# A change to a kernel

A Trainium2 kernel in Tile for eight cores. Each change is traced through the code before it is run; then its result is given, and at the end why.

## The inputs

From the reference program:

~~~python
D_MODEL = 1024
BATCH = 1
SEQ = 512
DEPTH = 2
GRID_W = 64
CTX_LEN = 256
EPS = 1e-6
POOL_WINDOWS = (2, 4, 8, 16)
POOL_GROUPS = 4
POOL_GROUP_DIM = D_MODEL // 16
POOL_WIDTH = POOL_GROUPS * POOL_GROUP_DIM
SGU_CHUNK = 128
SGU_HEADS = 4
SGU_HEAD_DIM = D_MODEL // 16
SGU_WIDTH = SGU_HEADS * SGU_HEAD_DIM
NA_HEAD_DIM = 64
NA_HEADS = D_MODEL // 128
NA_WIDTH = NA_HEADS * NA_HEAD_DIM
NA_KH = 8
NA_KW = 16
ROPE_THETA = 10000.0
N_BRANCH = 3
D_FF = 4 * D_MODEL
P_END = POOL_WIDTH
U_END = P_END + SGU_WIDTH
VS_END = U_END + SGU_WIDTH
Q_END = VS_END + NA_WIDTH
K_END = Q_END + NA_WIDTH
V_END = K_END + NA_WIDTH
PROJ_COLS = V_END + N_BRANCH * D_MODEL
SPLIT_POINTS = (P_END, U_END, VS_END, Q_END, K_END, V_END)
kernel_name = 'hybrid_pool_sgu_natten_diffusion_block'
_drawn_inputs = setup_float32
def setup_float32(seed: int = 0) -> dict:
    key = jax.random.key(0)
    ks = jax.random.split(key, 21)
    D = D_MODEL
    def nrm(k, shape, scale):
        return jax.random.normal(k, shape, jnp.float32) * scale
    return {
        'x': nrm(ks[0], (BATCH, SEQ, D), 1.0),
        'c': nrm(ks[1], (BATCH, D), 1.0),
        'ctx': nrm(ks[2], (BATCH, CTX_LEN, D), 1.0),
        'c_ctx': nrm(ks[3], (D,), 1.0),
        'norm1_g': 1.0 + nrm(ks[4], (DEPTH, D), 0.05),
        'norm2_g': 1.0 + nrm(ks[5], (DEPTH, D), 0.05),
        'w_mod': nrm(ks[6], (DEPTH, D, 6 * D), 0.5 * D ** -0.5),
        'b_mod': nrm(ks[7], (DEPTH, 6 * D), 0.02),
        'w_in': nrm(ks[8], (DEPTH, D, PROJ_COLS), D ** -0.5),
        'w_pool': nrm(ks[9], (DEPTH, POOL_GROUPS, POOL_GROUP_DIM, POOL_GROUP_DIM), POOL_GROUP_DIM ** -0.5),
        'pool_scale': 1.0 + nrm(ks[10], (DEPTH, POOL_WIDTH), 0.1),
        'sgu_w': nrm(ks[11], (DEPTH, SGU_HEADS, SGU_CHUNK, SGU_CHUNK), SGU_CHUNK ** -0.5),
        'sgu_b': 1.0 + nrm(ks[12], (DEPTH, SGU_HEADS, SGU_CHUNK), 0.1),
        'na_rpb': nrm(ks[13], (DEPTH, NA_HEADS, 2 * NA_KH - 1, 2 * NA_KW - 1), 0.5),
        'w_pool_out': nrm(ks[14], (DEPTH, POOL_WIDTH, D), POOL_WIDTH ** -0.5),
        'w_sgu_out': nrm(ks[15], (DEPTH, SGU_WIDTH, D), SGU_WIDTH ** -0.5),
        'w_attn_out': nrm(ks[16], (DEPTH, NA_WIDTH, D), NA_WIDTH ** -0.5),
        'w_o': nrm(ks[17], (DEPTH, D, D), D ** -0.5),
        'w_ff1': nrm(ks[18], (DEPTH, D, D_FF), D ** -0.5),
        'w_ff2': nrm(ks[19], (DEPTH, D_FF, D), D_FF ** -0.5),
        'final_g': 1.0 + nrm(ks[20], (D,), 0.05),
    }
def setup_float32(seed=0):
    import zlib
    import numpy as np
    out = dict(_drawn_inputs(seed))
    spreads = {}
    factors = {'ctx': 27.12, 'pool_scale': 2.698, 'na_rpb': 6.982, 'c_ctx': 8.0}
    for name, (base, spread) in spreads.items():
        noise = np.random.default_rng([zlib.crc32(name.encode()), seed]).standard_normal(out[name].shape)
        drawn = base * np.exp(spread * noise) if base else spread * noise
        out[name] = jnp.asarray(drawn.astype(out[name].dtype))
    for name, factor in factors.items():
        out[name] = (out[name] * factor).astype(out[name].dtype)
    return out
def setup_inputs():
    return {k: jnp.asarray(v).astype(jnp.bfloat16) for k, v in setup_float32(0).items()}
~~~

## The kernel

This version passes the check below. Parts that the changes do not touch are left out, as marked.

~~~python
import numpy as np
import ml_dtypes
from concourse import mybir, bass
BF = mybir.dt.bfloat16
F32 = mybir.dt.float32
F32R = mybir.dt.float32r
ALU = mybir.AluOpType
ACTF = mybir.ActivationFunctionType
AX = mybir.AxisListType
R8 = ("core_a", "core_b", "hbm")
R4 = ("core_a", "core_b")
GROUPS = [list(range(8))]
EPS = 1e-6
NEG = -1e30
C0 = (0, 8, 24, 32)
W0 = (0, 64, 192, 256)
ORDER = np.arange(512).reshape(8, 8, 8).transpose(1, 0, 2).reshape(512)
def input_shard_spec():
    return {
        "c": (None, R8),
        "c_ctx": (R8,),
        "w_mod": (None, R8, None),
# ... lines 23 to 34 left out
def _pool_matrix(L, w):
    m = np.zeros((L, L), np.float32)
    for t in range(L):
        lo, hi = max(t - w // 2, 0), min(t + (w - w // 2), L)
        m[lo:hi, t] = 1.0 / (hi - lo)
        m[t, t] -= 1.0
    return m
# ... lines 42 to 55 left out
    ident = np.eye(128, dtype=np.float32)
# ... lines 57 to 80 left out
def kernel(tc, ins, outs):
    nc = tc.nc
    out = outs[0]
    K = {k: nc.inline_tensor(v, name="cst_" + k) for k, v in _constants().items()}
    rpb_dram = nc.dram_tensor("rpb_pad", (2, 512), BF, kind="Internal")
    from contextlib import ExitStack
    with ExitStack() as ctx:
# ... lines 88 to 93 left out
        def T(shape, dt, name):
            return sb.tile(shape, dt, name=name)
        def mm(n=512, dt=F32, p=128):
            return ps.tile([p, n], dt, name="mm")
        CH = ("C", "A", "B")
        mats = T([128, 3, 128], BF, "mats")
        ident, anti, perm = mats[:, 0, :], mats[:, 1, :], mats[:, 2, :]
# ... lines 101 to 104 left out
        wmod, wqk, wnat, wg = [None, None], [None, None], [None, None], [None, None]
# ... lines 106 to 130 left out
        def load_mod(l, q, j0=0, j1=6):
            if j0 == 0:
                wmod[l] = sh1.tile([128, 6144], BF, name="wmod")
            q(out=wmod[l][:, 1024 * j0:1024 * j1], in_=ins["w_mod"][l][:, 1024 * j0:1024 * j1])
# ... lines 135 to 153 left out
        def load_win(l, out=None):
            w = ins["w_in"][l].rearrange("(k p) c -> p k c", p=128)
            q, p = (ld, pid) if l == 0 else (ld2, pida)
            def alloc():
                wqk[l] = sh1.tile([128, 8, 128], BF, name="wqk")
                wnat[l] = sh1.tile([128, 8, 192], BF, name="wnat")
            def piece(t, a, b, c0):
                return lambda: q(out=t[l][:, :, a:b], in_=w[:, :, bass.ds(c0, b - a)])
            todo = [lambda: (alloc(), piece(wqk, 0, 64, p * 64 + 768)()), piece(wqk, 64, 128, p * 64 + 1280),
                    piece(wnat, 0, 64, p * 64 + 1792), piece(wnat, 64, 96, p * 32 + 512),
                    piece(wnat, 96, 128, p * 32 + 256), piece(wnat, 128, 192, (p // 2) * 64)]
            if l == 0:
                todo.insert(2, lambda: load_x(0))
                for f in todo:
                    f()
            else:
                bulk.extend(todo)
        def load_gate(l, b, q, p):
            w = ins["w_in"][l].rearrange("(k p) c -> p k c", p=128)
            if b == 0:
                wg[l] = sh1.tile([128, 8, 3, 128], BF, name="wg")
            q(out=wg[l][:, :, b, :], in_=w[:, :, bass.ds(p * 128 + 2304 + b * 1024, 128)])
        def load_x(i):
            for hb in range(4 * i, 4 * i + 4):
                ld(out=xf["AB"[i]][64 * (hb % 2):64 * (hb % 2) + 64, (hb // 2) % 2, :], in_=xs[hb % 2][:, :, hb // 2])
# ... lines 179 to 199 left out
        def later(f):
            bulk.append(f)
        def dma(n=1):
            for _ in range(n):
                bulk.pop(0)()
        def later_mod(l, j):
            later(lambda: load_mod(l, ld2, j, j + 1))
        def later_merge(l):
            for w, nm, n in ((wpo, "w_pool_out", 2), (wso, "w_sgu_out", 2), (wao, "w_attn_out", 4), (wo, "w_o", 8)):
                later(lambda w=w, nm=nm, n=n: ld2(out=w[l][:], in_=ins[nm][l].rearrange("(q s) n -> q s n", s=n)))
        def later_ff(l):
            for i in range(4):
                later(lambda i=i: ld2(out=wf1[l][:, 2 * i:2 * i + 2, :],
                                      in_=ins["w_ff1"][l].rearrange("(k p) n -> p k n", p=128)[:, 2 * i:2 * i + 2, :]))
            for i in range(4):
                later(lambda i=i: ld2(out=wf2[l][:, i, :], in_=ins["w_ff2"][l][128 * i:128 * i + 128, :]))
# ... lines 216 to 230 left out
        onesb = T([128, 1], BF, "onesb")
# ... lines 232 to 235 left out
        def xbuf(shape, dt, name):
            t = T(shape, dt, name)
            xbufs.append(t)
            return t
        st_all, aT, aF = {}, {}, {}
# ... lines 241 to 245 left out
        for X in CH:
# ... lines 247 to 256 left out
        with tc.collective(replica_groups=GROUPS, shared_outs=[t[:] for t in xbufs], sems=53) as cc:
            nsem = [0]
            def send(dst, src, **pat):
                s = cc.sems[nsem[0]]
                nsem[0] += 1
                inc = cc.remote_dma_broadcast_einops(dst, src, remote_sem=s, **pat)
                cc.wait_inc(s, inc, acquire=[dst])
            def stream(X):
                return 1 if X == "C" else 0
            def off(X):
                return 256 if X == "B" else 0
# ... lines 268 to 276 left out
            def warm(n):
                if n:
                    p = mm(n=256)
                    for i in range(2 * n):
                        nc.tensor.matmul(p[:], warmt[:, 0:128], warmt[:], start=True, stop=True)
            M, G, shb, own, Gown, gh = {}, {}, {}, {}, {}, {}
            for l in range(2):
                M[l] = T([128, 48, 2], F32, f"M{l}")
            def mod_send(l, key, j0, j1):
                n = 16 * (j1 - j0)
                mp = mm(n=n)
                for i in range(8 * (j1 - j0)):
                    g = 8 * j0 + i
                    nc.tensor.matmul(mp[:, 2 * i:2 * i + 2], wmod[l][:, g * 128:(g + 1) * 128], sc2[:], start=True, stop=True)
                ml = T([128, n], F32, f"ml{key}")
                nc.vector.tensor_copy(ml[:], mp[:])
                send(mod_all[key][:], ml[:], repeat="R p f -> S p R f")
            def mod_recv(l, key, j0, j1):
                m = M[l][:, 8 * j0:8 * j1, :]
                nc.vector.tensor_reduce(m.rearrange("p g s -> p (g s)"), mod_all[key][:].rearrange("p r f -> p f r"),
                                        axis=AX.X, op=ALU.add)
                nc.vector.tensor_tensor(m, m, bcol[:, 48 * l + 8 * j0:48 * l + 8 * j1].unsqueeze(2).broadcast_to(
                    (128, 8 * (j1 - j0), 2)), ALU.add)
                for w, (j, v0) in ((1, (1, 0)), (2, (4, 16))):
                    if j0 <= j < j1:
                        G[l, w] = T([128, 8, 2], F32, f"G{l}{w}")
                        gn = vcol[:, v0 + 8 * l:v0 + 8 * l + 8].unsqueeze(2).broadcast_to((128, 8, 2))
                        nc.vector.scalar_tensor_tensor(G[l, w][:], M[l][:, 8 * j:8 * j + 8, :], 1.0, gn, ALU.add, ALU.mult)
            def pick(dst, src, n):
                t = wk.tile([128, 12, 8], F32, name="pick")
                nc.vector.tensor_tensor(t[:, 0:n, :], src, oh[:].unsqueeze(1).broadcast_to((128, n, 8)), ALU.mult)
                nc.vector.tensor_reduce(dst, t[:, 0:n, :], axis=AX.X, op=ALU.add)
            def mod_own(l):
                own[l] = T([128, 2, 6], F32, f"own{l}")
                t = wk.tile([128, 2, 6, 8], F32, name="pick")
# ... lines 312 to 327 left out
            def vectors():
                vT = pst.tile([128, 40 + 96], BF, name="tp")
                nc.tensor.transpose(vT[:, 0:40], vrow[:], ident[0:40, 0:40])
                nc.tensor.transpose(vT[:, 40:136], bmrow[:], ident[0:96, 0:96])
                nc.vector.tensor_copy(vcol[:], vT[:, 0:40])
                nc.vector.tensor_copy(bcol[:], vT[:, 40:136])
            xn, x0 = {}, {}
            def x_stat(X):
                x0[X] = T([128, 4], F32, f"x0{X}")
                jk = wk.tile([128, 1024], BF, name="junk", tag="u")
                nc.scalar.activation(jk[:], xf[X][:, 0, :], ACTF.Square, accum_out=x0[X][:, 0:1])
                jk = wk.tile([128, 1024], BF, name="junk", tag="u")
                nc.vector.tensor_tensor_reduce(jk[:], xf[X][:, 1, :], xf[X][:, 1, :], 1.0, 0.0, ALU.mult,
                                               ALU.add, x0[X][:, 1:2])
            def x_rstd(X):
                nc.vector.tensor_scalar(x0[X][:, 0:2], x0[X][:, 0:2], 1.0 / 1024, EPS, ALU.mult, ALU.add)
                nc.gpsimd.tensor_tensor(x0[X][:, 2:4], x0[X][:, 0:2], mhalf[:, 0:2], ALU.pow)
            xl = T([128, 8], F32, "xl")
            def xl_stat():
                so = T([128, 4], F32, "xlo")
                for t in range(2):
                    jk = wk.tile([128, 128], BF, name="junk2", tag="nrm")
                    nc.vector.tensor_tensor_reduce(jk[:], x_sb[:, 2 + t, :], x_sb[:, 2 + t, :], 1.0, 0.0, ALU.mult,
                                                   ALU.add, so[:, t:t + 1])
                for t in range(2, 4):
                    jk = wk.tile([128, 128], BF, name="junk3", tag="nrm3")
                    nc.scalar.activation(jk[:], x_sb[:, 2 + t, :], ACTF.Square, accum_out=so[:, t:t + 1])
                send(stx[:], so[:], repeat="R p t -> S p R t")
            def xl_rstd():
                nc.vector.tensor_reduce(xl[:, 0:4], stx[:].rearrange("p r t -> p t r"), axis=AX.X, op=ALU.add)
                nc.vector.tensor_scalar(xl[:, 0:4], xl[:, 0:4], 1.0 / 1024, EPS, ALU.mult, ALU.add)
                nc.gpsimd.tensor_tensor(xl[:, 4:8], xl[:, 0:4], mhalf[:, 0:4], ALU.pow)
            def x_norm(X):
                xn[X] = wk.tile([128, 2, 1024], BF, name="xn", tag="fs")
                for i in range(2):
                    r = x0["C"][:, 2 + i:3 + i] if X == "C" else xl[:, 4 + 2 * "AB".index(X) + i:5 + 2 * "AB".index(X) + i]
                    nc.vector.tensor_scalar(xn[X][:, i, :], xf[X][:, i, :], r, None, ALU.mult)
            xtp = {}
            def x_t(X, k4):
                tp = pst.tile([128, 4, 256], BF, name="tp")
                for kk in range(4):
                    for i in range(2):
                        nc.tensor.transpose(tp[:, kk, i * 128:(i + 1) * 128],
                                            xn[X][:, i, (4 * k4 + kk) * 128:(4 * k4 + kk + 1) * 128], ident)
                xtp[X, k4] = tp
            def x_ev(X, k4, a=0, b=4):
                s = stream(X)
                tp = xtp[X, k4]
                for kk in range(a, b):
                    k = 4 * k4 + kk
                    if k4:
                        nc.scalar.activation(aT[X][:, k, :], tp[:, kk, :], ACTF.Identity,
                                             bias=M[0][:, k, s:s + 1], scale=G[0, 1][:, k, s:s + 1])
                    else:
                        nc.vector.tensor_scalar(aT[X][:, k, :], tp[:, kk, :], G[0, 1][:, k, s:s + 1],
                                                M[0][:, k, s:s + 1], ALU.mult, ALU.add)
            hT = {X: T([128, 256], F32, f"h{X}") for X in CH}
            def residual(X):
                tp = pst.tile([128, 256], BF, name="tp")
                for i in range(2):
                    nc.tensor.transpose(tp[:, i * 128:(i + 1) * 128], x_sb[:, 2 * "CAB".index(X) + i, :], ident)
                nc.vector.tensor_copy(hT[X][:], tp[:])
            rs = {X: T([128, 2], F32R, f"rs{X}") for X in CH}
            rsF = {X: T([128, 2], F32, f"rsF{X}") for X in "AB"}
            rb = {X: T([128, 256], F32, f"rb{X}") for X in CH}
            sqs = {}
            def h_send(l, w, X):
                s = stream(X)
                a = wk.tile([128, 256], BF, name="amod")
                g = vown[:, 4:5] if l == 2 else Gown[l, w][:, s:s + 1]
                nc.vector.tensor_scalar(a[:], hT[X][:], g, None, ALU.mult)
                sq = wk.tile([128, 256], BF, name="sq")
                nc.scalar.activation(sq[:], hT[X][:], ACTF.Square)
                send((aT if (l, w) == (1, 1) else aF)[X][:], a[:], repeat="R p t -> S p R t")
                sqs[X] = sq
            def stat_send(l, w, X):
                sq = sqs[X]
                sp = mm(n=2)
                for j in range(2):
                    nc.tensor.matmul(sp[:, j:j + 1], sq[:, j * 128:(j + 1) * 128], onesb[:], start=True, stop=True)
                st = wk.tile([128, 2], F32, name="stats")
                nc.vector.tensor_scalar(st[:], sp[:], 1.0 / 1024, EPS / 8, ALU.mult, ALU.add)
                send(st_all[l, w, X][:], st[:], repeat="R p t -> S p R t")
            def rstd_a(l, w, X):
                ms = wk.tile([128, 2], F32, name="ms")
                nc.vector.tensor_reduce(ms[:], st_all[l, w, X][:].rearrange("p r t -> p t r"), axis=AX.X, op=ALU.add)
                nc.gpsimd.tensor_tensor((rsF if l == 2 else rs)[X][:], ms[:], mhalf[:, 0:2], ALU.pow)
            def rstd_b(X):
                p = mm(n=256)
                for j in range(2):
                    nc.tensor.matmul(p[:, j * 128:(j + 1) * 128], rs[X][:, j:j + 1].broadcast_to((128, 128)), identf[:],
                                     start=True, stop=True)
                nc.scalar.copy(rb[X][:], p[:])
            bqk, bg, brow, bf = {}, {}, {}, {}
            def win_bias(l):
# ... lines 423 to 431 left out
                for s, n in ((0, 192), (1, 64)):
# ... lines 433 to 436 left out
                    nc.scalar.copy(brow[l, s][:], rp[:])
            def ffn_bias(l):
                bp = mm(n=8)
                for m in range(4):
                    for k in range(8):
                        nc.tensor.matmul(bp[:, 2 * m:2 * m + 2], wf1[l][:, k, m * 128:(m + 1) * 128], shb[l, 2][:, k, :],
                                         start=(k == 0), stop=(k == 7))
                bf[l] = T([128, 4, 2], F32, f"bf{l}")
                nc.vector.tensor_copy(bf[l][:].rearrange("p m s -> p (m s)"), bp[:])
# ... lines 446 to 459 left out
            def tiles(s):
                return [("C", 0), ("C", 1)] if s == "C" else [("A", 0), ("A", 1), ("B", 0), ("B", 1)]
            qs, qkp = {}, {}
            def win_qk(l, X):
                qk = mm(n=256)
                for k in range(8):
                    nc.tensor.matmul(qk[:], wqk[l][:, k, :], aT[X][:, k, :], start=(k == 0), stop=(k == 7))
                qkp[X] = qk
            def qk_ev(l, X):
                qk = qkp[X]
                if X == "C":
                    if l == 0:
                        nc.scalar.activation(d["qcT"][:], qk[0:64, :], ACTF.Copy, scale=0.125)
                        nc.vector.tensor_copy(d["kcT"][:], qk[64:128, :])
                    else:
                        nc.vector.tensor_tensor(d["kcT"][:], qk[64:128, :], rb[X][64:128, :], ALU.mult)
                        nc.vector.tensor_scalar(d["kcT"][:], d["kcT"][:], bkc[:], None, ALU.add)
                    return
                o = off(X)
                q_sb = wk.tile([128, 256], BF, name="q_sb")
                if l == 0:
                    nc.scalar.copy(q_sb[:], qk[:])
                else:
                    nc.vector.tensor_tensor(q_sb[:], qk[:], rb[X][:], ALU.mult)
                    nc.vector.tensor_scalar(q_sb[:], q_sb[:], bqk[l][:, 0:1], None, ALU.add)
                qs[X] = q_sb
            def rope_r(X):
                rot = mm(n=256)
                nc.tensor.matmul(rot[:], perm, qs[X][:], start=True, stop=True)
                qs["r" + X] = rot
            def rope_v(X):
                o = off(X)
                q_sb, rot = qs[X], qs["r" + X]
                t1 = wk.tile([128, 256], BF, name="t1", tag="t1")
                nc.vector.tensor_tensor(t1[:], q_sb[:], cs[:, 0, o:o + 256], ALU.mult)
                t2 = wk.tile([128, 256], BF, name="t2", tag="z1")
                nc.vector.tensor_tensor(t2[:], rot[:], cs[:, 1, o:o + 256], ALU.mult)
                nc.vector.tensor_tensor(d["kT"][:, o:o + 256], t1[64:128, :], t2[64:128, :], ALU.add)
                nc.vector.tensor_tensor(d["qT"][:, o:o + 256], t1[0:64, :], t2[0:64, :], ALU.add)
            def rope(X):
                rope_r(X)
                rope_v(X)
            npp = {}
            def win_nat(l, X, kv_only=False, mid=None):
                n = 64 if kv_only else 192
                p = mm(n=2 * n)
                for j in range(2):
                    for k in range(8):
                        nc.tensor.matmul(p[:, j * n:(j + 1) * n], aT[X][:, k, j * 128:(j + 1) * 128],
                                         wnat[l][:, k, 0:n], start=(k == 0), stop=(k == 7))
                    if mid and j == 0:
                        mid()
                npp[X] = p
            def nat_ev(l, X, kv_only=False):
                n = 64 if kv_only else 192
                p = npp[X]
                s = stream(X)
                for j in range(2):
                    if l == 0:
                        nc.scalar.copy(nat[X][:, j, 0:n], p[:, j * n:(j + 1) * n])
                    else:
                        nc.vector.scalar_tensor_tensor(nat[X][:, j, 0:n], p[:, j * n:(j + 1) * n], rs[X][:, j:j + 1],
                                                       brow[l, s][:, 0:n], ALU.mult, ALU.add)
            def nat_bn(X):
                j0 = 2 if X == "B" else 0
                for j in range(2):
                    nc.vector.bn_stats(d["bs" + ("C" if X == "C" else "L")][:, j0 + j, :], nat[X][:, j, 64:96])
            def vshift(X):
                for i, lo, hi in (((0, ("A", 0), ("A", 1)),) if X == "A" else ((1, ("A", 1), ("B", 0)), (2, ("B", 0), ("B", 1)))):
                    nc.gpsimd.tensor_copy(vsh[0:64, i, :], nat[lo[0]][64:128, lo[1], 0:64])
                    nc.gpsimd.tensor_copy(vsh[64:128, i, :], nat[hi[0]][0:64, hi[1], 0:64])
            def vtile(o):
                if o % 128:
                    return vsh[:, o // 128, :]
                return nat["AB"[o // 256]][:, (o // 128) % 2, 0:64]
            gps = {}
            def gate_mm(l, X, b):
                g = gps[X, b] = mm(n=256)
                for k in range(8):
                    nc.tensor.matmul(g[:], wg[l][:, k, b, :], aT[X][:, k, :], start=(k == 0), stop=(k == 7))
            def gate_ev(l, X, b):
                g = gps[X, b]
                if l == 0:
                    nc.scalar.activation(tg[X][:, b, :], g[:], ACTF.Tanh, scale=0.5)
                else:
                    t = wk.tile([128, 256], BF, name="gt", tag="t1")
                    nc.vector.tensor_tensor(t[:], g[:], rb[X][:], ALU.mult)
                    nc.scalar.activation(tg[X][:, b, :], t[:], ACTF.Tanh, scale=0.5, bias=bg[l][:, 2 * b:2 * b + 1])
            def gates(l, X, bs):
                for b in bs:
                    gate_mm(l, X, b)
                    gate_ev(l, X, b)
            def sgu_stats(l, s):
                send(ss_all[l, s][:], d["bs" + s][:], repeat="R p t f -> S p R t f")
            pbs = {}
            def pool(l, s):
                n = 2 if s == "C" else 4
                m = pcm if s == "C" else plm
                pp = mm(n=n * 128, p=64)
                for k, (X, j) in enumerate(tiles(s)):
                    nc.tensor.matmul(pp[:], nat[X][:, j, 128:192], m[:, k, :], start=(k == 0), stop=(k == n - 1))
                pb = wk.tile([64, n * 128], BF, name="pb")
                nc.scalar.copy(pb[:], pp[:])
                pbs[s] = pb
            def pool_b(l, s):
                n = 2 if s == "C" else 4
                pb = pbs[s]
                py = mm(n=n * 128, p=32)
                nc.tensor.matmul(py[:], wpl[:, l, :], pb[:], start=True, stop=True)
                nc.vector.tensor_scalar(d["brp" + s][:], py[:], pscale[:, l:l + 1], None, ALU.mult)
                send(pl_all[s][:], d["brp" + s][:], repeat="R (p s) t -> S (R p) s t", sizes=dict(s=2))
            vn, rrs = {}, {}
            def sgu_norm(l, s):
                n = 2 if s == "C" else 4
                ag = wk.tile([128, n, 2], F32, name="ag")
                for j in range(n):
                    nc.vector.bn_aggr(ag[:, j, :], ss_all[l, s][:, :, j, :])
                rv = wk.tile([128, n], F32, name="rv")
                nc.vector.tensor_scalar(rv[:], ag[:, :, 1], EPS, None, ALU.add)
                rr = wk.tile([128, n], F32, name="rr")
                nc.gpsimd.tensor_tensor(rr[:], rv[:], mhalf[:, 0:n], ALU.pow)
                rrs[s] = (ag, rr)
            def sgu_norm_b(s):
                n = 2 if s == "C" else 4
                ag, rr = rrs[s]
                vn[s] = wk.tile([128, n, 32], BF, name="vn" + s)
                nt = nat["C"] if s == "C" else natL
                dv = wk.tile([128, n, 32], F32, name="dv")
                nc.vector.tensor_tensor(dv[:], nt[:, :, 64:96], ag[:, :, 0:1].broadcast_to((128, n, 32)), ALU.subtract)
                nc.vector.tensor_tensor(vn[s][:], dv[:], rr[:].unsqueeze(2).broadcast_to((128, n, 32)), ALU.mult)
            sos = {}
            def sgu_mix(l, s):
                n = 2 if s == "C" else 4
                mx = mm(n=n * 32)
                so = wk.tile([128, n * 32], BF, name="so")
                if s == "C":
                    nc.tensor.matmul(mx[:], sguT[l][:, 0:128], vn[s][:].rearrange("p a b -> p (a b)"), start=True, stop=True)
                for jp, (X, j) in enumerate(tiles(s)):
                    if s == "L":
                        for k in range(4):
                            nc.tensor.matmul(mx[:, jp * 32:(jp + 1) * 32], sguB[l][:, k, jp * 128:(jp + 1) * 128],
                                             vn[s][:, k, :], start=(k == 0), stop=(k == 3))
                b = (sgub[:, l:l + 1].broadcast_to((128, n)) if s == "C" else sgubs[l][:]).unsqueeze(2).broadcast_to((128, n, 32))
                nt = nat["C"] if s == "C" else natL
                mb = wk.tile([128, n, 32], F32, name="dv")
                nc.vector.tensor_tensor(mb[:], mx[:].rearrange("p (n c) -> p n c", c=32), b, ALU.add)
                nc.vector.tensor_tensor(so[:].rearrange("p (n c) -> p n c", c=32), mb[:], nt[:, :, 96:128], ALU.mult)
                sos[s] = so
            def sgu_out(s):
                n = 2 if s == "C" else 4
                so = sos[s]
                tp = pst.tile([32, n * 128], BF, name="tp")
                for j in range(n):
                    nc.tensor.transpose(tp[:, j * 128:(j + 1) * 128], so[:, j * 32:(j + 1) * 32], ident)
                nc.scalar.copy(d["brs" + s][:], tp[:])
                send(sg_all[s][:], d["brs" + s][:], repeat="R (p s) t -> S (R p) s t", sizes=dict(s=2))
            Pt, PTt = {}, {}
            Ss = {}
            def soft_m(key, n):
                S = Ss[key]
                nm = wk.tile([128, 1], F32, name="nm")
                nc.vector.tensor_reduce(nm[:], S, axis=AX.X, op=ALU.max, negate=True)
                P = pp3.tile([128, n], BF, name="P")
                sm = pp3.tile([128, 1], F32, name="sm")
                nc.scalar.activation(P[:], S, ACTF.Exp, bias=nm[:, 0:1], accum_out=sm[:])
                Pt[key] = (P, sm)
            def soft_n(key):
                P, sm = Pt[key]
                rc = wk.tile([128, 1], F32, name="rc")
                nc.vector.reciprocal(rc[:], sm[:])
                nc.vector.tensor_scalar(P[:], P[:], rc[:, 0:1], None, ALU.mult)
                Pt[key] = P
            def att_t(key, n, act=False):
                tp = pst.tile([128, n], BF, name="tp")
                for i in range(n // 128):
                    nc.tensor.transpose(tp[:, i * 128:(i + 1) * 128], Pt[key][:, i * 128:(i + 1) * 128], ident)
                PT = wk.tile([128, n // 128, 128], BF, name="PT")
                if act or key in (1, 3) or n == 256:
                    nc.scalar.copy(PT[:], tp[:].rearrange("p (i q) -> p i q", q=128))
                else:
                    nc.vector.tensor_copy(PT[:], tp[:].rearrange("p (i q) -> p i q", q=128))
                PTt[key] = PT
            def ctx_s(j):
                S = mm(n=256)
                nc.tensor.matmul(S[:], d["qcT"][:, j * 128:(j + 1) * 128], d["kcT"][:], start=True, stop=True)
                Ss["C", j] = S[:]
            def ctx_o(j):
                O = mm(n=128, p=64)
                for i in range(2):
                    nc.tensor.matmul(O[:], nat["C"][:, i, 0:64], PTt["C", j][:, i, :], start=(i == 0), stop=(i == 1))
                nc.scalar.copy(bra["C"][:, j * 128:(j + 1) * 128], O[:])
            def lat_s(l, blk):
                S = mm()
                q = d["qT"][:, 128 * blk:128 * blk + 128]
                w = W0[blk]
                nc.tensor.matmul(S[:, 0:256], anti, bias[l][:, blk, :], start=True, stop=False, skip_group_check=True)
                nc.tensor.matmul(S[:, 0:256], q, d["kT"][:, w:w + 256], start=False, stop=True, skip_group_check=True)
                nc.tensor.matmul(S[:, 256:512], q, d["kcT"][:], start=True, stop=True, skip_group_check=True)
                Ss[blk] = S[:]
            def lat_o(blk):
                O = mm(n=128, p=64)
                for i in range(4):
                    lhs = vtile(W0[blk] + 128 * i) if i < 2 else nat["C"][:, i - 2, 0:64]
                    nc.tensor.matmul(O[:], lhs, PTt[blk][:, i, :], start=(i == 0), stop=(i == 3))
                nc.scalar.copy(bra["AB"[blk // 2]][:, 128 * (blk % 2):128 * (blk % 2) + 128], O[:])
            def att_send(X):
                send(at_all[X][:], bra[X][:], repeat="R (p s) t -> S (R p) s t", sizes=dict(s=4))
            mz = {}
            def merge_b(l, X, b):
                s = "C" if X == "C" else "L"
                w, src, n, o = ((wpo[l], pl_all[s], 2, off(X)), (wso[l], sg_all[s], 2, off(X)),
                                (wao[l], at_all[X], 4, 0))[b]
                pp = mm(n=256)
                for k in range(n):
                    nc.tensor.matmul(pp[:], w[:, k, :], src[:, k, o:o + 256], start=(k == 0), stop=(k == n - 1))
                zz = wk.tile([128, 256], BF, name=f"z{b}", tag=f"z{b}")
                nc.vector.scalar_tensor_tensor(zz[:], tg[X][:, b, :], 1.0, pp[:], ALU.add, ALU.mult)
                mz[X, b] = zz
            def merge_y(X, a=0, b=1, c=2):
                z = mz[X, a]
                nc.vector.tensor_tensor(z[:], z[:], mz[X, b][:], ALU.add)
                y = wk.tile([128, 256], BF, name="y")
                nc.vector.tensor_tensor(y[:], z[:], mz[X, c][:], ALU.add)
                send(y_all[X][:], y[:], repeat="R (p s) t -> S (R p) s t", sizes=dict(s=8))
            def merge(l, X):
                for b in range(3):
                    merge_b(l, X, b)
                merge_y(X)
            def proj_o(l, X):
                mp = mm(n=256)
                for k in range(8):
                    nc.tensor.matmul(mp[:], wo[l][:, k, :], y_all[X][:, k, :], start=(k == 0), stop=(k == 7))
                s = stream(X)
                nc.vector.scalar_tensor_tensor(hT[X][:], mp[:], gh[l][:, s:s + 1], hT[X][:], ALU.mult, ALU.add)
                h_send(l, 2, X)
            ut = {}
            rt, fps = {}, {}
            def ffn1(l, X, m2, mid=None):
                s = stream(X)
                if m2 == 0:
                    ut[X] = wk.tile([128, 4, 256], BF, name="u", tag="u")
# ... lines 701 to 709 left out
            def ffn1_ev(l, X, m2):
                s = stream(X)
                fp = fps[X, m2]
                r = rt[X, m2] = wk.tile([128, 2, 256], BF, name="r")
                for mi in range(2):
                    nc.vector.tensor_tensor(r[:, mi, :], fp[:, mi * 256:(mi + 1) * 256], rb[X][:], ALU.mult)
                for mi in range(2):
                    nc.scalar.activation(r[:, mi, :], r[:, mi, :], ACTF.Relu, bias=bf[l][:, 2 * m2 + mi, s:s + 1])
            def ffn1_sq(X, m2):
                for mi in range(2):
                    nc.vector.tensor_tensor(ut[X][:, 2 * m2 + mi, :], rt[X, m2][:, mi, :], rt[X, m2][:, mi, :], ALU.mult)
            fst = {}
            def ffn2(l, X, m2):
                if m2 == 0:
                    fst[X] = wk.tile([128, 8, 256], BF, name="fs", tag="fs")
# ... lines 725 to 738 left out
            def ffn_sum(l, X):
                sp = mm(n=256)
                for r in range(8):
                    nc.tensor.matmul(sp[:], ident, y_all[X][:, r, :], start=(r == 0), stop=(r == 7))
                s = stream(X)
                nc.vector.scalar_tensor_tensor(hT[X][:], sp[:], own[l][:, s, 5:6], hT[X][:], ALU.mult, ALU.add)
                h_send(l + 1, 1, X)
            def halves(t, h):
                return t[:, :, 128 * h:128 * h + 128]
            def ffn2_h(h):
                fs = wk.tile([128, 8, 128], BF, name="fsh", tag="u")
                for b in range(2):
                    fp = mm()
                    for mi in range(4):
                        m = 4 * b + mi
                        for k in range(4):
                            nc.tensor.matmul(fp[:, mi * 128:(mi + 1) * 128], wf2[1][:, k, m * 128:(m + 1) * 128],
                                             ut["B"][:, k, 128 * h:128 * h + 128], start=(k == 0), stop=(k == 3))
                    dst = fs[:, 4 * b:4 * b + 4, :].rearrange("p a b -> p (a b)")
                    if b:
                        nc.vector.tensor_copy(dst, fp[:])
                    else:
                        nc.scalar.copy(dst, fp[:])
                send(halves(y_all["B"], h), fs[:], rearrange="R p S t -> S p R t")
            def sum_h(h):
                sp = mm(n=128)
                for r in range(8):
                    nc.tensor.matmul(sp[:], ident, y_all["B"][:, r, 128 * h:128 * h + 128], start=(r == 0), stop=(r == 7))
                hh = hT["B"][:, 128 * h:128 * h + 128]
                nc.vector.scalar_tensor_tensor(hh, sp[:], own[1][:, 0, 5:6], hh, ALU.mult, ALU.add)
                a = wk.tile([128, 128], BF, name="amodh")
                nc.vector.tensor_scalar(a[:], hh, vown[:, 4:5], None, ALU.mult)
                sq = wk.tile([128, 128], BF, name="sqh")
                nc.scalar.activation(sq[:], hh, ACTF.Square)
                send(halves(aF["B"], h), a[:], repeat="R p t -> S p R t")
                sqs["B", h] = sq
            def stat_h(h):
                sp = mm(n=1)
                nc.tensor.matmul(sp[:], sqs["B", h][:], onesb[:], start=True, stop=True)
                st = wk.tile([128, 1], F32, name="statsh")
                nc.vector.tensor_scalar(st[:], sp[:], 1.0 / 1024, EPS / 8, ALU.mult, ALU.add)
                send(st_all[2, 1, "B"][:, :, h:h + 1], st[:], repeat="R p t -> S p R t")
            def rstd_h(h):
                ms = wk.tile([128, 1], F32, name="msh")
                nc.vector.tensor_reduce(ms[:], st_all[2, 1, "B"][:, :, h:h + 1].rearrange("p r t -> p t r"), axis=AX.X, op=ALU.add)
                nc.gpsimd.tensor_tensor(rsF["B"][:, h:h + 1], ms[:], mhalf[:, 0:1], ALU.pow)
            sguT, sguB, sgubs, bias = [], [], [], []
            def sgu_prep(l):
                tp = pst.tile([128, 128], BF, name="tp")
                nc.tensor.transpose(tp[:], sguw[:, l, :], ident)
                t = T([128, 128], BF, f"sguT{l}")
                nc.vector.tensor_copy(t[:], tp[:])
                tb = T([128, 4, 512], BF, f"sguB{l}")
                tbs = T([128, 4], F32, f"sgubs{l}")
                sguT.append(t)
                sguB.append(tb)
                sgubs.append(tbs)
            sgub_s = {}
            def sgu_prep_b(l):
                t, tbs = sguT[l], sgubs[l]
                bs = mm(n=4)
                for j in range(4):
                    nc.tensor.matmul(bs[:, j:j + 1], sel[:, j, :], sgub[:, l:l + 1], start=True, stop=True)
                nc.vector.tensor_copy(tbs[:], bs[:])
                bp = mm()
                for j in range(4):
                    nc.tensor.matmul(bp[:, j * 128:(j + 1) * 128], sel[:, j, :], t[:], start=True, stop=True)
                x = sgub_s[l] = wk.tile([128, 4, 128], BF, name="sgux", tag="u")
                nc.scalar.copy(x[:].rearrange("p j c -> p (j c)"), bp[:])
            def sgu_x(l, j):
                for r in range(2):
                    src = sgub_s[l][:, j].rearrange("p (r h c) -> p r h c", r=2, h=8)[:, r].unsqueeze(2).broadcast_to((128, 8, 4, 8))
                    dst = sguB[l][:, j, :].rearrange("p (h i r c) -> p r h i c", h=8, i=4, r=2)[:, r]
                    msk = cm[:].unsqueeze(1).unsqueeze(3).broadcast_to((128, 8, 4, 8))
                    nc.gpsimd.tensor_tensor(dst, src, msk, ALU.mult)
            def bias_prep(l):
                for blk in range(4):
                    o = 16 + C0[blk] - 16 * blk
                    g = bass.AP(graw[l].tensor, graw[l][:, o:].offset, [graw[l][:].ap[0], [8, 4], [31, 8], [1, 8]])
                    nc.gpsimd.tensor_tensor(bias_t[l][:, blk], g, mask[:, blk].unsqueeze(2).broadcast_to((128, 4, 8, 8)), ALU.add)
                bias.append(bias_t[l][:].rearrange("p n a b c -> p n (a b c)"))
            def soft2(key, n):
                soft_n(key)
                att_t(key, n)
            def f1(l, X, m2, mid=None):
                ffn1(l, X, m2, mid)
                ffn1_ev(l, X, m2)
# ... lines 826 to 1042 left out
            ffn_sum(0, "B")
            win_nat(1, "A", mid=lambda: stat_send(1, 1, "B"))
            rope_r("A")
            nat_ev(1, "A")
            nat_bn("A")
            dma(1)
            rstd_a(1, 1, "C")
            rope_v("A")
            vshift("A")
            win_qk(1, "C")
            win_nat(1, "C", kv_only=True)
            gate_mm(1, "A", 0)
            rstd_b("C")
            dma(1)
            qk_ev(1, "C")
            nat_ev(1, "C", kv_only=True)
            rstd_a(1, 1, "B")
            gate_ev(1, "A", 0)
            win_qk(1, "B")
            rstd_b("B")
            qk_ev(1, "B")
            lat_s(1, 0)
            soft_m(0, 512)
            dma(1)
            win_nat(1, "B", mid=lambda: rope_r("B"))
            rope_v("B")
            lat_s(1, 1)
            soft_n(0)
            lat_s(1, 2)
            att_t(0, 512, True)
            soft_m(1, 512)
            nat_ev(1, "B")
            nat_bn("B")
            sgu_stats(1, "L")
            vshift("B")
            gate_mm(1, "A", 1)
            soft_m(2, 512)
            lat_o(0)
            lat_s(1, 3)
            dma(2)
            soft_n(1)
            att_t(1, 512, True)
            pool(1, "L")
            soft_m(3, 512)
            soft_n(2)
            gate_ev(1, "A", 1)
            lat_o(1)
            att_send("A")
            att_t(2, 512, True)
            soft_n(3)
            sgu_norm(1, "L")
            pool_b(1, "L")
            lat_o(2)
            att_t(3, 512, True)
            gate_mm(1, "A", 2)
            dma(2)
            lat_o(3)
            att_send("B")
            sgu_norm_b("L")
            sgu_mix(1, "L")
            gate_ev(1, "A", 2)
            gate_mm(1, "B", 0)
            sgu_out("L")
            gate_ev(1, "B", 0)
            gate_mm(1, "B", 1)
            gate_ev(1, "B", 1)
            ffn_bias(1)
            merge_b(1, "A", 2)
            gate_mm(1, "B", 2)
            gate_ev(1, "B", 2)
            merge_b(1, "A", 0)
            merge_b(1, "A", 1)
            merge_y("A", 2, 0, 1)
            merge_b(1, "B", 2)
            merge_b(1, "B", 0)
            merge_b(1, "B", 1)
            merge_y("B", 2, 0, 1)
            proj_o(1, "A")
            warm(2)
            stat_send(1, 2, "A")
            warm(4)
            proj_o(1, "B")
            ffn1(1, "A", 0)
            rstd_a(1, 2, "A")
            stat_send(1, 2, "B")
            ffn1(1, "A", 1)
# ... lines 1129 to 1150 left out
            stat_h(0)
            rstd_a(2, 1, "A")
            sum_h(1)
            stat_h(1)
            otp, osb = {}, {}
            def rows_t(X, j, pools=(pst, pst)):
                for half in range(2):
                    q = pools[half]
                    tp = otp[X, j, half] = q.tile([128, 512], BF, name="tp" if q is pst else "mm")
                    for r in range(4):
                        nc.tensor.transpose(tp[:, r * 128:(r + 1) * 128],
                                            aF[X][:, half * 4 + r, j * 128:(j + 1) * 128], ident)
            def rows_e(X, j):
                i = "AB".index(X)
                o_sb = wk.tile([128, 1024], BF, name="o_sb", tag="fs" if X == "B" else "u")
                nc.vector.tensor_scalar(o_sb[:, 512:1024], otp[X, j, 1][:], rsF[X][:, j:j + 1], None, ALU.mult)
                nc.scalar.activation(o_sb[:, 0:512], otp[X, j, 0][:], ACTF.Copy, scale=rsF[X][:, j:j + 1])
                for h in range(2):
                    dst = out[0].rearrange("(r h c) d -> h r c d", r=8, h=8)[4 * i + 2 * j + h]
                    (nc.sync, nc.scalar)[h if X == "B" else 0].dma_start(out=dst, in_=o_sb[64 * h:64 * h + 64, :])
            rows_t("A", 0)
            rows_t("A", 1, (pst, ps))
            rows_e("A", 0)
# ... lines 1174 to 1181 left out
~~~

## The check

Each version is built for the chip and then run in the instruction-level simulator with its race detector on. The run must end, and the outputs must be finite and agree with the reference within bounds. A version can fail by a data race, a semaphore race, a deadlock, NaN or inf, wrong values, a read of memory that it has not written, or a refusal by the build. The simulator fills memory that was never written with NaN and refuses most reads of bytes that still belong to an earlier tile. Tile gives a tile its slot at its first write; tiles of one tag take their slots in the order in which the code first writes them, while other ready work may be reordered; a deadlock over slots is found when the kernel is built.

## Change 1, to the kernel above

~~~diff
--- before.py
+++ after.py
@@ -160,8 +160,8 @@
             def piece(t, a, b, c0):
                 return lambda: q(out=t[l][:, :, a:b], in_=w[:, :, bass.ds(c0, b - a)])
             todo = [lambda: (alloc(), piece(wqk, 0, 64, p * 64 + 768)()), piece(wqk, 64, 128, p * 64 + 1280),
-                    piece(wnat, 0, 64, p * 64 + 1792), piece(wnat, 64, 96, p * 32 + 512),
-                    piece(wnat, 96, 128, p * 32 + 256), piece(wnat, 128, 192, (p // 2) * 64)]
+                    piece(wnat, 0, 64, p * 64 + 1792), piece(wnat, 160, 192, p * 32 + 512),
+                    piece(wnat, 64, 96, p * 32 + 256), piece(wnat, 96, 160, (p // 2) * 64)]
             if l == 0:
                 todo.insert(2, lambda: load_x(0))
                 for f in todo:
@@ -391,13 +391,22 @@
             rsF = {X: T([128, 2], F32, f"rsF{X}") for X in "AB"}
             rb = {X: T([128, 256], F32, f"rb{X}") for X in CH}
             sqs = {}
+            def out_order(t):
+                return t.rearrange("p (h r c) -> p r h c", h=2, r=8)
+            def out_split(t):
+                return t.rearrange("p (r h c) -> p r h c", h=2, r=8)
             def h_send(l, w, X):
                 s = stream(X)
                 a = wk.tile([128, 256], BF, name="amod")
                 g = vown[:, 4:5] if l == 2 else Gown[l, w][:, s:s + 1]
-                nc.vector.tensor_scalar(a[:], hT[X][:], g, None, ALU.mult)
                 sq = wk.tile([128, 256], BF, name="sq")
-                nc.scalar.activation(sq[:], hT[X][:], ACTF.Square)
+                if l < 2:
+                    nc.vector.tensor_scalar(a[:], hT[X][:], g, None, ALU.mult)
+                    nc.scalar.activation(sq[:], hT[X][:], ACTF.Square)
+                for j in range(2 if l == 2 else 0):
+                    t = slice(128 * j, 128 * j + 128)
+                    nc.vector.tensor_scalar(out_split(a[:, t]), out_order(hT[X][:, t]), g, None, ALU.mult)
+                    nc.scalar.activation(out_split(sq[:, t]), out_order(hT[X][:, t]), ACTF.Square)
                 send((aT if (l, w) == (1, 1) else aF)[X][:], a[:], repeat="R p t -> S p R t")
                 sqs[X] = sq
             def stat_send(l, w, X):
@@ -500,30 +509,30 @@
                 rope_r(X)
                 rope_v(X)
             npp = {}
-            def win_nat(l, X, kv_only=False, mid=None):
-                n = 64 if kv_only else 192
+            def win_nat(l, X, a=0, b=192, mid=None):
+                n = b - a
                 p = mm(n=2 * n)
                 for j in range(2):
                     for k in range(8):
                         nc.tensor.matmul(p[:, j * n:(j + 1) * n], aT[X][:, k, j * 128:(j + 1) * 128],
-                                         wnat[l][:, k, 0:n], start=(k == 0), stop=(k == 7))
+                                         wnat[l][:, k, a:b], start=(k == 0), stop=(k == 7))
                     if mid and j == 0:
                         mid()
-                npp[X] = p
-            def nat_ev(l, X, kv_only=False):
-                n = 64 if kv_only else 192
-                p = npp[X]
+                npp[X, a] = p
+            def nat_ev(l, X, a=0, b=192):
+                n = b - a
+                p = npp[X, a]
                 s = stream(X)
                 for j in range(2):
                     if l == 0:
-                        nc.scalar.copy(nat[X][:, j, 0:n], p[:, j * n:(j + 1) * n])
+                        nc.scalar.copy(nat[X][:, j, a:b], p[:, j * n:(j + 1) * n])
                     else:
-                        nc.vector.scalar_tensor_tensor(nat[X][:, j, 0:n], p[:, j * n:(j + 1) * n], rs[X][:, j:j + 1],
-                                                       brow[l, s][:, 0:n], ALU.mult, ALU.add)
+                        nc.vector.scalar_tensor_tensor(nat[X][:, j, a:b], p[:, j * n:(j + 1) * n], rs[X][:, j:j + 1],
+                                                       brow[l, s][:, a:b], ALU.mult, ALU.add)
             def nat_bn(X):
                 j0 = 2 if X == "B" else 0
                 for j in range(2):
-                    nc.vector.bn_stats(d["bs" + ("C" if X == "C" else "L")][:, j0 + j, :], nat[X][:, j, 64:96])
+                    nc.vector.bn_stats(d["bs" + ("C" if X == "C" else "L")][:, j0 + j, :], nat[X][:, j, 160:192])
             def vshift(X):
                 for i, lo, hi in (((0, ("A", 0), ("A", 1)),) if X == "A" else ((1, ("A", 1), ("B", 0)), (2, ("B", 0), ("B", 1)))):
                     nc.gpsimd.tensor_copy(vsh[0:64, i, :], nat[lo[0]][64:128, lo[1], 0:64])
@@ -557,7 +566,7 @@
                 m = pcm if s == "C" else plm
                 pp = mm(n=n * 128, p=64)
                 for k, (X, j) in enumerate(tiles(s)):
-                    nc.tensor.matmul(pp[:], nat[X][:, j, 128:192], m[:, k, :], start=(k == 0), stop=(k == n - 1))
+                    nc.tensor.matmul(pp[:], nat[X][:, j, 96:160], m[:, k, :], start=(k == 0), stop=(k == n - 1))
                 pb = wk.tile([64, n * 128], BF, name="pb")
                 nc.scalar.copy(pb[:], pp[:])
                 pbs[s] = pb
@@ -585,7 +594,7 @@
                 vn[s] = wk.tile([128, n, 32], BF, name="vn" + s)
                 nt = nat["C"] if s == "C" else natL
                 dv = wk.tile([128, n, 32], F32, name="dv")
-                nc.vector.tensor_tensor(dv[:], nt[:, :, 64:96], ag[:, :, 0:1].broadcast_to((128, n, 32)), ALU.subtract)
+                nc.vector.tensor_tensor(dv[:], nt[:, :, 160:192], ag[:, :, 0:1].broadcast_to((128, n, 32)), ALU.subtract)
                 nc.vector.tensor_tensor(vn[s][:], dv[:], rr[:].unsqueeze(2).broadcast_to((128, n, 32)), ALU.mult)
             sos = {}
             def sgu_mix(l, s):
@@ -603,7 +612,7 @@
                 nt = nat["C"] if s == "C" else natL
                 mb = wk.tile([128, n, 32], F32, name="dv")
                 nc.vector.tensor_tensor(mb[:], mx[:].rearrange("p (n c) -> p n c", c=32), b, ALU.add)
-                nc.vector.tensor_tensor(so[:].rearrange("p (n c) -> p n c", c=32), mb[:], nt[:, :, 96:128], ALU.mult)
+                nc.vector.tensor_tensor(so[:].rearrange("p (n c) -> p n c", c=32), mb[:], nt[:, :, 64:96], ALU.mult)
                 sos[s] = so
             def sgu_out(s):
                 n = 2 if s == "C" else 4
@@ -767,9 +776,9 @@
                 hh = hT["B"][:, 128 * h:128 * h + 128]
                 nc.vector.scalar_tensor_tensor(hh, sp[:], own[1][:, 0, 5:6], hh, ALU.mult, ALU.add)
                 a = wk.tile([128, 128], BF, name="amodh")
-                nc.vector.tensor_scalar(a[:], hh, vown[:, 4:5], None, ALU.mult)
+                nc.vector.tensor_scalar(out_split(a[:]), out_order(hh), vown[:, 4:5], None, ALU.mult)
                 sq = wk.tile([128, 128], BF, name="sqh")
-                nc.scalar.activation(sq[:], hh, ACTF.Square)
+                nc.scalar.activation(out_split(sq[:]), out_order(hh), ACTF.Square)
                 send(halves(aF["B"], h), a[:], repeat="R p t -> S p R t")
                 sqs["B", h] = sq
             def stat_h(h):
@@ -1050,73 +1059,75 @@
             rope_v("A")
             vshift("A")
             win_qk(1, "C")
-            win_nat(1, "C", kv_only=True)
+            win_nat(1, "C", 0, 64)
             gate_mm(1, "A", 0)
             rstd_b("C")
-            dma(1)
+            gate_ev(1, "A", 0)
+            dma(1)
+            rstd_a(1, 1, "B")
             qk_ev(1, "C")
-            nat_ev(1, "C", kv_only=True)
-            rstd_a(1, 1, "B")
-            gate_ev(1, "A", 0)
+            win_nat(1, "B", 160, 192)
             win_qk(1, "B")
             rstd_b("B")
+            nat_ev(1, "B", 160, 192)
+            nat_bn("B")
+            sgu_stats(1, "L")
             qk_ev(1, "B")
             lat_s(1, 0)
             soft_m(0, 512)
             dma(1)
-            win_nat(1, "B", mid=lambda: rope_r("B"))
+            win_nat(1, "B", 0, 160, mid=lambda: rope_r("B"))
             rope_v("B")
+            nat_ev(1, "C", 0, 64)
+            nat_ev(1, "B", 0, 160)
+            vshift("B")
             lat_s(1, 1)
+            soft_m(1, 512)
             soft_n(0)
             lat_s(1, 2)
             att_t(0, 512, True)
-            soft_m(1, 512)
-            nat_ev(1, "B")
-            nat_bn("B")
-            sgu_stats(1, "L")
-            vshift("B")
             gate_mm(1, "A", 1)
             soft_m(2, 512)
+            soft_n(1)
             lat_o(0)
             lat_s(1, 3)
-            dma(2)
-            soft_n(1)
             att_t(1, 512, True)
+            soft_m(3, 512)
+            sgu_norm(1, "L")
+            soft_n(2)
             pool(1, "L")
-            soft_m(3, 512)
-            soft_n(2)
-            gate_ev(1, "A", 1)
             lat_o(1)
             att_send("A")
             att_t(2, 512, True)
             soft_n(3)
-            sgu_norm(1, "L")
+            sgu_norm_b("L")
+            gate_ev(1, "A", 1)
             pool_b(1, "L")
+            dma(2)
+            att_t(3, 512, True)
             lat_o(2)
-            att_t(3, 512, True)
+            sgu_mix(1, "L")
             gate_mm(1, "A", 2)
-            dma(2)
             lat_o(3)
             att_send("B")
-            sgu_norm_b("L")
-            sgu_mix(1, "L")
+            sgu_out("L")
             gate_ev(1, "A", 2)
+            dma(2)
             gate_mm(1, "B", 0)
-            sgu_out("L")
             gate_ev(1, "B", 0)
+            merge_b(1, "A", 2)
             gate_mm(1, "B", 1)
-            gate_ev(1, "B", 1)
-            ffn_bias(1)
-            merge_b(1, "A", 2)
-            gate_mm(1, "B", 2)
-            gate_ev(1, "B", 2)
             merge_b(1, "A", 0)
             merge_b(1, "A", 1)
             merge_y("A", 2, 0, 1)
+            gate_ev(1, "B", 1)
+            gate_mm(1, "B", 2)
+            gate_ev(1, "B", 2)
             merge_b(1, "B", 2)
             merge_b(1, "B", 0)
             merge_b(1, "B", 1)
             merge_y("B", 2, 0, 1)
+            ffn_bias(1)
             proj_o(1, "A")
             warm(2)
             stat_send(1, 2, "A")
@@ -1165,9 +1176,8 @@
                 o_sb = wk.tile([128, 1024], BF, name="o_sb", tag="fs" if X == "B" else "u")
                 nc.vector.tensor_scalar(o_sb[:, 512:1024], otp[X, j, 1][:], rsF[X][:, j:j + 1], None, ALU.mult)
                 nc.scalar.activation(o_sb[:, 0:512], otp[X, j, 0][:], ACTF.Copy, scale=rsF[X][:, j:j + 1])
-                for h in range(2):
-                    dst = out[0].rearrange("(r h c) d -> h r c d", r=8, h=8)[4 * i + 2 * j + h]
-                    (nc.sync, nc.scalar)[h if X == "B" else 0].dma_start(out=dst, in_=o_sb[64 * h:64 * h + 64, :])
+                dst = out[0].rearrange("(r g c) d -> g r c d", r=8, g=4)[2 * i + j]
+                nc.sync.dma_start(out=dst, in_=o_sb[:])
             rows_t("A", 0)
             rows_t("A", 1, (pst, ps))
             rows_e("A", 0)
~~~

### Trace

1. The diff, hunk by hunk.
- `load_win`: columns of `wnat` change: v at 0:64, u at 64:96, pool at 96:160, the SGU gate vs at 160:192.
- `h_send`: new helpers `out_order` and `out_split`; for `l == 2` the writes of `a` and `sq` become two permuted halves.
- `win_nat`/`nat_ev`: `kv_only` becomes a range `a, b`; `npp` is keyed `[X, a]`.
- `nat_bn`, `pool`, `sgu_norm_b`, `sgu_mix`: new column slices of `nat`.
- `sum_h`: permuted writes of `amodh` and `sqh`.
- Layer 1 schedule: `win_nat(1, "B")` split in two; `sgu_stats`, `nat_ev("C")`, `soft_m(1)`, `sgu_norm`, `gate_ev`, merges, `ffn_bias` and `dma` moved. Tags `mm`, `tp`, `P`, `PT`, `t1`, `z*`, `dv`.
- `rows_e`: two 64-row stores become one 128-row store on sync.

2. Column layout. `w_in` has pool at 0, u at 256, vs at 512, v at 1792. `piece(wnat, 160, 192, p * 32 + 512)` is vs, 32 wide. `piece(wnat, 64, 96, p * 32 + 256)` is u. `piece(wnat, 96, 160, (p // 2) * 64)` is pool, 64 wide. With 0:64 these cover 0..191 once.
 Readers: `nat_bn` 160:192 is vs; `sgu_norm_b` 160:192 is vs, 32 wide against `(128, n, 32)`; `sgu_mix` 64:96 is u; `pool` 96:160 is 64 wide against `mm(..., p=64)`; `vshift`, `vtile` and `ctx_o` keep 0:64. Every printed reader follows its writer.

3. Do the biases follow the new columns? `win_bias` is partly left out. Its loop `for s, n in ((0, 192), (1, 64))` gives widths that match 0:192 for the latents and 0:64 for the context. `nat_ev` reads `brow[l, s][:, a:b]`: B uses s=0 with 160:192 and 0:160, C uses s=1 with 0:64. All are inside the printed widths; the fill lines are unseen.

4. `npp` keys. Layer 1 writes `npp["C", 0]`, `npp["B", 160]`, `npp["B", 0]`, and the three `nat_ev` calls read just these. The default call for A writes and reads `npp["A", 0]`. PSUM: the split tiles need 2·32 fp32 = 256 bytes and 2·160 = 1280 bytes, each inside a 2 KiB bank. Group j=0 ends at k=7 before j=1 starts. By the Trainium skill's PSUM page a starting matmul clears written-bits of the bank and leaves data, so j=0's finished sums survive.

5. Does the split of B leave part of `nat["B"]` unread or read early? 160:192 is evacuated first, then `nat_bn("B")` reads only that range, then `sgu_stats`. `d["bsL"]` rows 0,1 come from `nat_bn("A")` before, rows 2,3 from B. `rs["B"]`, needed by the first evacuation, comes from `rstd_a(1, 1, "B")`, now issued before it; its statistics were sent in the `mid` of `win_nat(1, "A")`. Columns 0:160 arrive before `vshift("B")`, `pool`, `sgu_mix` and `lat_o`. No read precedes its write.

6. Late `nat_ev(1, "C", 0, 64)`. Its first reader is `lat_o`, `nat["C"][:, i - 2, 0:64]` for i=2,3; `lat_o(0)` comes after `lat_s(1, 2)`. It still precedes. `kcT` is written by `qk_ev(1, "C")` before `lat_s(1, 0)`. `lat_s(1, 1)` reads `kT` 64:320, after `rope_v("B")`. Closed by order.

7. Could the longer life of the C tile in `mm` deadlock? First writes run: qk C, nat C, gate A0, rb C, nat B tail, qk B, rb B, S0, nat B, rot B inside `mid`, S1. nat C is released by a DVE op whose operands are only its PSUM, `rs["C"]` and `brow`; no later `mm` tile is among those. qk C needs rb C, three tiles on, as before (qk C, nat C, gate A0, rb C). qk B is followed at once by rb B. nat B tail needs `rs["B"]` only. rot B is allocated between the halves of nat B and needs `qs["B"]`, from qk B. By operands, waits point backwards except qk→rb, whose distances do not grow. The number of `mm` slots is in left-out lines.

8. Softmax and later tags. P order stays 0,1,2,3; P3 needs at most P0's release, by `att_t(0)`, which stands earlier. `att_t(3)` now precedes `lat_o(2)`: if PT had one slot, PT3 would wait for `lat_o(2)`, which needs PT2 and an `mm` tile O2. O2 precedes mx, gate A2 and O3 and needs nothing of PT3. No cycle.
 mx now precedes O3: it needs `vn`, hence all cores' `sgu_stats`, sent long before and independent of O3. The pair `dv` runs dv→vn→mx→mb, forwards. Tag `t1` order is unchanged: rope A, gate A0, rope B, gate A1, A2, B0, B1, B2. Gate B1 stays open across merges of A, but by operands its evacuation needs only `rb["B"]` and `bg`. z tiles of A die in `merge_y("A")`, before the first z of B.

9. `dma` counts. Removed: 1+1+2+2 = 6. Added: 1+1+2+2 = 6, so `bulk` empties equally. Three single pops still precede `gate_mm(1, "A", 1)`; the first pair precedes `gate_mm(1, "A", 2)` and the last pair precedes `gate_mm(1, "B", 0)` and every merge, as before. `ffn_bias(1)` moves later, after all of them and before `ffn1(1, "A", 0)`, which leaves `bf[1]` in time for `ffn1_ev`.

10. Semaphores and remote buffers. `send` takes a fresh `cc.sems[nsem[0]]`; the number of sends does not change, since `h_send` still sends once, so 53 holds. All cores run one order. Could a peer overwrite a buffer still in use? `ss_all[1, "L"]` is keyed by layer. Layer-1 `y_all["A"]` is sent after gates that read `aT["A"]`, which every peer sent after its `ffn_sum(0, "A")` read `y_all["A"]`; B likewise. `pl_all`, `sg_all`, `at_all` were read in layer 0's merges, earlier still. Closed.

11. Output permutation. `ORDER` puts tokens in (h, r, c), 8 each. A 128 tile has two h, eight r, eight c. `out_order` reads column h·64+r·8+c; `out_split` writes r·16+h·8+c. First: (0,0,0) 0→0. Middle: h=1, r=0, c=0: column 64→8. Last: 127→127.
 The store: `(r g c) d -> g r c d`, r=8, g=4, c=16, index 2i+j; partition r·16+k goes to row 64r+16(2i+j)+k. Token h=1,r=0,c=0 of A, j=0 sits at partition 8 and goes to row 8, its original row 0·64+1·8+0. For B, j=1, last: 448+48+15 = 511. Correct.

12. Are the row scales permuted alike? `sq` takes the same permutation, and `stat_send`/`stat_h` give one statistic per permuted column, which becomes the partition of `rsF`. `rows_t` transposes `aF` columns of the same tile. Only halves of 128 permute within themselves, so `st_all` column j still fits. `hT` itself is not permuted. Both halves of `a` and `sq` are written, so the send reads no unwritten bytes. For `l < 2` the old lines run.

13. Operand legality. The permuted patterns have three free dims inside SBUF, same partitions, within four dims. The store pairs `[128, 1024]` with 8×16×1024, equal counts; the partition stays dim 0 on the SBUF side.

14. Weighing. The riskiest new access is the final store with its permuted statistics, closed by `[2 * i + j]` agreeing with `out_split(sq[:, t])`. Next is the longer-held `mm` tile of C, whose reader's operands need nothing later. Left-out calls and the slot count leave some doubt. A pass is forecast.

Verdict before the run: it passes the check (chance of passing: 87 in 100).

### Result

The version passed the check.

## Why change 1 passed

A near version was refused by the build:

~~~text
AssertionError: matmul: the stationary operand (lhsT) lowers to [[256, 128], [8, 8], [64, 2], [1, 8]], which must be a [K, M] pattern with exactly one free dimension (got 4 dims including the partition dim); slice or rearrange lhsT so its free dims merge (the compiler back end: "RHS AP can only have one free dimension")
~~~

From that version to this one:

~~~diff
--- before.py
+++ after.py
@@ -394,11 +394,18 @@
             def out_order(t):
                 return t.rearrange("p (h r c) -> p r h c", h=2, r=8)
+            def out_split(t):
+                return t.rearrange("p (r h c) -> p r h c", h=2, r=8)
             def h_send(l, w, X):
                 s = stream(X)
                 a = wk.tile([128, 256], BF, name="amod")
                 g = vown[:, 4:5] if l == 2 else Gown[l, w][:, s:s + 1]
-                nc.vector.tensor_scalar(a[:], hT[X][:], g, None, ALU.mult)
                 sq = wk.tile([128, 256], BF, name="sq")
-                nc.scalar.activation(sq[:], hT[X][:], ACTF.Square)
+                if l < 2:
+                    nc.vector.tensor_scalar(a[:], hT[X][:], g, None, ALU.mult)
+                    nc.scalar.activation(sq[:], hT[X][:], ACTF.Square)
+                for j in range(2 if l == 2 else 0):
+                    t = slice(128 * j, 128 * j + 128)
+                    nc.vector.tensor_scalar(out_split(a[:, t]), out_order(hT[X][:, t]), g, None, ALU.mult)
+                    nc.scalar.activation(out_split(sq[:, t]), out_order(hT[X][:, t]), ACTF.Square)
                 send((aT if (l, w) == (1, 1) else aF)[X][:], a[:], repeat="R p t -> S p R t")
                 sqs[X] = sq
@@ -407,6 +414,5 @@
                 sp = mm(n=2)
                 for j in range(2):
-                    t = sq[:, j * 128:(j + 1) * 128]
-                    nc.tensor.matmul(sp[:, j:j + 1], out_order(t) if l == 2 else t, onesb[:], start=True, stop=True)
+                    nc.tensor.matmul(sp[:, j:j + 1], sq[:, j * 128:(j + 1) * 128], onesb[:], start=True, stop=True)
                 st = wk.tile([128, 2], F32, name="stats")
                 nc.vector.tensor_scalar(st[:], sp[:], 1.0 / 1024, EPS / 8, ALU.mult, ALU.add)
@@ -771,12 +777,12 @@
                 nc.vector.scalar_tensor_tensor(hh, sp[:], own[1][:, 0, 5:6], hh, ALU.mult, ALU.add)
                 a = wk.tile([128, 128], BF, name="amodh")
-                nc.vector.tensor_scalar(a[:], hh, vown[:, 4:5], None, ALU.mult)
+                nc.vector.tensor_scalar(out_split(a[:]), out_order(hh), vown[:, 4:5], None, ALU.mult)
                 sq = wk.tile([128, 128], BF, name="sqh")
-                nc.scalar.activation(sq[:], hh, ACTF.Square)
+                nc.scalar.activation(out_split(sq[:]), out_order(hh), ACTF.Square)
                 send(halves(aF["B"], h), a[:], repeat="R p t -> S p R t")
                 sqs["B", h] = sq
             def stat_h(h):
                 sp = mm(n=1)
-                nc.tensor.matmul(sp[:], out_order(sqs["B", h][:]), onesb[:], start=True, stop=True)
+                nc.tensor.matmul(sp[:], sqs["B", h][:], onesb[:], start=True, stop=True)
                 st = wk.tile([128, 1], F32, name="statsh")
                 nc.vector.tensor_scalar(st[:], sp[:], 1.0 / 1024, EPS / 8, ALU.mult, ALU.add)
@@ -1165,5 +1171,5 @@
                     for r in range(4):
                         nc.tensor.transpose(tp[:, r * 128:(r + 1) * 128],
-                                            out_order(aF[X][:, half * 4 + r, j * 128:(j + 1) * 128]), ident)
+                                            aF[X][:, half * 4 + r, j * 128:(j + 1) * 128], ident)
             def rows_e(X, j):
                 i = "AB".index(X)
~~~

The easiest place to break was the token permutation that the single store per tile requires. `out[0].rearrange("(r g c) d -> g r c d", r=8, g=4)[2 * i + j]` wants partition r·16 + h·8 + c, while `hT` keeps h·64 + r·8 + c.

The version permutes where the elementwise ops write: `nc.scalar.activation(out_split(sq[:, t]), out_order(hT[X][:, t]), ACTF.Square)`, and the same for `a` and in `sum_h`. So `a`, `sq`, the statistics, `rsF` and the transposed rows share one order, and the later matmul and transpose operands are plain 128-column slices.

The near version left `sq` and `a` in the old order and permuted on read, with `out_order(t) if l == 2 else t`, `out_order(sqs["B", h][:])` and `out_order(aF[X][...])`, each a stationary operand. The build refused it: the lhsT lowered to `[[256, 128], [8, 8], [64, 2], [1, 8]]`, three free dims where one is allowed. The partition step of 256 fits a `[128, 256]` tile such as `sq`, so the `stat_send` operand is likely the one named.

The deciding rule, one free dimension for lhsT, comes from the message. VectorE and ScalarE took the three-dimensional patterns in the passing build. Chip behaviour: not run.

The trace in hindsight. The forecast was right. Steps 11 to 13 decided it: the index map, the matching row scales, and the operand check. Step 13 covers the elementwise patterns and the store; it never says that the matmul and transpose operands stay plain slices, which is the point the near version shows.

Step 9 is false in its count. The diff removes 1+2+2 = 5 pops and adds 1+2+2 = 5; the sixth on each side is the `dma(1)` after `soft_m(0, 512)`, an unchanged line. The totals are still equal, so its conclusion about `bulk` holds, and its claims on the order of the pops are true.

Steps 3, 7 and 8 rested on left-out bias lines and slot counts; the pass settles them for build and simulator.

To carry over. When a change permutes tokens for an output store, check that the data, its statistics and its row scales share the new order, and that the permutation does not leave a matmul's stationary operand with more than one free dimension.
